# A change to a kernel

A Trainium2 kernel in Tile. Each change is traced through the code before it is run; then its result is given, and at the end why.

## The inputs

From the reference program:

~~~python
D_MODEL = 1024
BATCH = 1
SEQ = 512
DEPTH = 1
DEC_BATCH = 8
DEC_SEQ = 4
PAST_LEN = 4096
PAGE_SIZE = 128
BR_WIDTH = D_MODEL
N_BRANCH = 4
SSD_HEAD_DIM = 64
SSD_HEADS = BR_WIDTH // SSD_HEAD_DIM
SSD_GROUPS = 2
SSD_STATE = 128
SSD_CONV = 4
SSD_CONV_DIM = BR_WIDTH + 2 * SSD_GROUPS * SSD_STATE
S5_GROUP = 16
S5_GROUPS = BR_WIDTH // S5_GROUP
S5_STATE = 64
ML_HEADS = 4
ML_HEAD_DIM = BR_WIDTH // ML_HEADS
MEM_TOKENS = 256
XA_HEADS = 4
XA_HEAD_DIM = BR_WIDTH // XA_HEADS
CHUNK = 64
EPS = 1e-6
IN_SIZES = (BR_WIDTH, SSD_CONV_DIM, SSD_HEADS, BR_WIDTH, BR_WIDTH, BR_WIDTH, BR_WIDTH, BR_WIDTH,
            ML_HEADS, ML_HEADS, BR_WIDTH, BR_WIDTH, BR_WIDTH, BR_WIDTH, N_BRANCH * D_MODEL)
D_IN = sum(IN_SIZES)
kernel_name = 'hybrid_ssd_s5_mlstm_memxattn_step'
_first_inputs = setup_inputs
_narrow_inputs = setup_inputs
~~~

The reference program's inputs, by name, type and shape:

~~~text
x_prompt: float32 [1, 512, 1024]
x_sample: float32 [8, 4, 1024]
mem_prompt: float32 [1, 256, 1024]
cache_mem_k: float32 [1, 8, 256, 4, 256]
cache_mem_v: float32 [1, 8, 256, 4, 256]
state_ssd_conv: float32 [1, 8, 3, 1536]
state_ssd: float32 [1, 8, 16, 64, 128]
state_s5_re: float32 [1, 8, 64, 64]
state_s5_im: float32 [1, 8, 64, 64]
state_mlstm_c: float32 [1, 8, 4, 256, 256]
state_mlstm_n: float32 [1, 8, 4, 256]
state_mlstm_m: float32 [1, 8, 4]
norm_in: float32 [1, 1024]
w_in: float32 [1, 1024, 15896]
b_gate: float32 [1, 4096]
b_igate: float32 [1, 4]
b_fgate: float32 [1, 4]
ssd_conv_w: float32 [1, 4, 1536]
ssd_conv_b: float32 [1, 1536]
ssd_dt_bias: float32 [1, 16]
ssd_a_log: float32 [1, 16]
ssd_d: float32 [1, 16]
ssd_norm: float32 [1, 1024]
s5_a_re: float32 [1, 64, 64]
s5_a_im: float32 [1, 64, 64]
s5_log_dt: float32 [1, 64]
s5_b_re: float32 [1, 64, 64, 16]
s5_b_im: float32 [1, 64, 64, 16]
s5_c_re: float32 [1, 64, 16, 64]
s5_c_im: float32 [1, 64, 16, 64]
s5_d: float32 [1, 1024]
s5_glu_w: float32 [1, 1024, 1024]
s5_glu_b: float32 [1, 1024]
ml_norm: float32 [1, 4, 256]
mem_norm: float32 [1, 1024]
w_mem_kv: float32 [1, 1024, 2048]
w_down: float32 [1, 4, 1024, 1024]
w_out: float32 [1, 1024, 1024]
final_norm: float32 [1024]
~~~

## The kernel

This version passes the check below. Parts that the changes do not touch are left out, as marked.

~~~python
from contextlib import ExitStack
import concourse.bass as bass
import concourse.tile as tile
from concourse import mybir
from concourse.masks import make_identity
from concourse._compat import with_exitstack
F32 = mybir.dt.float32
F32R = mybir.dt.float32r
AF = mybir.ActivationFunctionType
ALU = mybir.AluOpType
AX = mybir.AxisListType
PSUM = bass.MemoryType.PSUM
MUL, ADD, SUB, MAX, MIN = ALU.mult, ALU.add, ALU.subtract, ALU.max, ALU.min
P = 128
D = 1024
TP = 512
NB = 8
TS = 32
NT = TP + TS
HALF = NT // 2
NK = D // P
EPS = 1e-6
NEG = -1.0e30
GSQ = (0.7978845608028654 * 0.044715) ** 0.5
C_Z_SSD, C_XBC, C_DT, C_U, C_Z_S5 = 0, 1024, 2560, 2576, 3600
C_Q, C_K, C_V, C_I, C_F, C_O, C_Z_ML = 4624, 5648, 6672, 7696, 7700, 7704, 8728
C_QX, C_ZX, C_G = 9752, 10776, 11800
@with_exitstack
def hybrid_kernel(ctx: ExitStack, tc: tile.TileContext, I, O):
    nc = tc.nc
    V, G, S, T = nc.vector, nc.gpsimd, nc.scalar, nc.tensor
    dma = nc.sync.dma_start
    cst = ctx.enter_context(tc.tile_pool(name="cst", bufs=1))
    wp = ctx.enter_context(tc.tile_pool(name="wp", bufs=2))
    psg = ctx.enter_context(tc.tile_pool(name="psg", bufs=2, space=PSUM))
    pst = ctx.enter_context(tc.tile_pool(name="pst", bufs=4, space=PSUM))
    def ctile(shape, name, dt=F32):
        return cst.tile(shape, dt, name=name, tag=name)
    def bank(name="bk"):
        return pst.tile([P, 512], F32, name=name, tag="bk")
    def bc(ap, axis, n):
        ap = ap.unsqueeze(axis)
        shape = list(ap.shape)
        shape[axis] = n
        return ap.to_broadcast(shape)
    def copy(eng, out, in_):
        if eng is S:
            S.copy(out, in_)
        else:
            eng.tensor_copy(out, in_)
    def tt(eng, out, a, b, op):
        eng.tensor_tensor(out, a, b, op)
    def stt(out, a, s, b, op0, op1):
        V.scalar_tensor_tensor(out, a, s, b, op0, op1)
    def cmul(e1, e2, outr, outi, ar, ai, br, bi, t1, t2):
        tt(e1, outr, ar, br, MUL)
        tt(e2, t1, ai, bi, MUL)
        tt(e1, outr, outr, t1, SUB)
        tt(e2, outi, ar, bi, MUL)
        tt(e1, t2, ai, br, MUL)
        tt(e2, outi, outi, t2, ADD)
    st0 = ctx.enter_context(ExitStack())
    x0 = st0.enter_context(tc.tile_pool(name="x0", bufs=2, side="right", reuse_waits="tile"))
    def load(w):
        raw = wp.tile([P, NK, P], F32, name="raw", tag="raw", bufs=3)
        dma(raw, w.rearrange("(k p) c -> p k c", p=P))
        return raw
    def wcols(c0):
        return I["w_in"][0][:, c0:c0 + P]
    xn, qraw = [], []
    QL = (2, 3, 4)
    nrow = x0.tile([P, D], F32, name="nrow", tag="nrow", bufs=1)
    for c in range(5):
        xt = x0.tile([P if c < 4 else TS, D], F32, name="xt", tag=f"xt{c}", bufs=1)
        dma(xt, I["x_prompt"][0, c * P:(c + 1) * P, :] if c < 4 else I["x_sample"].rearrange("b t d -> (b t) d"))
        xn.append(xt)
        if c == 0:
            dma(nrow, I["norm_in"].to_broadcast([P, D]))
        if c in QL:
            qraw.append(load(wcols(C_QX + len(qraw) * P)))
    ident = ctile([P, P], "ident")
    make_identity(nc, ident)
# ... lines 83 to 88 left out
    def exp_pow(out, x):
        p = x.shape[0]
        e = ecol[0:p, :]
        while len(e.shape) < len(x.shape):
            e = e.unsqueeze(1)
        tt(G, out, e.to_broadcast(list(x.shape)), x, ALU.pow)
    def rsqrt_col(out, ss, scale):
        p, n = ss.shape
        G.tensor_scalar(out, ss, scale, EPS, MUL, ADD)
        tt(G, out, out, nhalf[0:p, :].to_broadcast([p, n]), ALU.pow)
    mneg = ctile([P, P], "mneg")
# ... lines 100 to 126 left out
    kst = [cst.tile([P, 2, NT], F32R, name=f"kst{q}", tag=f"st{q}") for q in range(4)]
    merged = ctile([P, NK, NT], "merged")
    x2, o2 = (xh, xl), (oh, ol)
    ev = ctx.enter_context(tc.tile_pool(name="ev", bufs=2))
    def halves(t):
        return t.rearrange("p (a t) -> p a t", a=2)
    def unit(w, op, perm=False, raw=None, cols=HALF, nh=2, apart=False, later=False, cuts=None):
        if raw is None:
            raw = load(w)
        hi = wp.tile([P, NK, P], F32R, name="whi", tag="whi")
        lo = wp.tile([P, NK, P], F32R, name="wlo", tag="wlo")
        rv, hv, lv = raw, hi, lo
        if perm:
            rv = raw.rearrange("p k (g c) -> p k g c", c=16)
            hv = hi.rearrange("p k (c g) -> p k g c", g=8)
            lv = lo.rearrange("p k (c g) -> p k g c", g=8)
        S.copy(hv, rv)
        tt(V, lv, rv, hv.bitcast(F32), SUB)
        ps = psg.tile([P, 2, 512], F32, name="pu", tag="pu")
        xhi, xlo = op
        def part(rng):
            for k in range(NK):
                for wt, xt, first in ((hi, xhi, k == 0), (hi, xlo, False), (lo, xhi, False)):
                    last = k == NK - 1 and wt is lo
                    for a in rng:
                        c0, c1 = cuts[a] if cuts else (a * cols, (a + 1) * cols)
                        T.matmul(ps[:, a, 0:c1 - c0], wt[:, k, :], xt[:, k, c0:c1], start=first, stop=last)
        if later:
            return ps, part
        for rng in ([(a,) for a in range(nh)] if apart else (range(nh),)):
            part(rng)
        return ps
    def zgate(pool, c0, tag="zz", bufs=None):
        pu = unit(wcols(c0), x2)
        z = pool.tile([P, NT], F32, name="zz", tag=tag, bufs=bufs)
        S.activation(halves(z), pu[:, :, 0:HALF], AF.Tanh, scale=0.5)
        stt(halves(z), halves(z), 1.0, pu[:, :, 0:HALF], ADD, MUL)
        return z
    def put(hv, lv, v, scale):
        S.activation(hv, v, AF.Copy, scale=scale)
        stt(lv, v, scale, hv.bitcast(F32), MUL, SUB)
    def take(src, scale):
        for i in range(NK):
            put(oh[:, i, :], ol[:, i, :], src[i], scale)
    def gate_down(k, first=False, ahead=2, place=None):
        gq = []
        def gate(i):
            pg = unit(wcols(C_G + k * D + i * P), x2)
            g = place(i) if place else ev.tile([P, NT], F32, name="gt", tag="gt")
            S.activation(halves(g), pg[:, :, 0:HALF], AF.Tanh, scale=0.5, bias=colh("b_gate", k * NK + i))
            gq.append(g)
        for i in range(ahead):
            gate(i)
            yield
        for i in range(NK):
            g = gq[i]
            pd = unit(I["w_down"][0, k][:, i * P:(i + 1) * P], o2)
            if first:
                stt(halves(merged[:, i, :]), halves(g), 1.0, pd[:, :, 0:HALF], ADD, MUL)
            else:
                stt(halves(g), halves(g), 1.0, pd[:, :, 0:HALF], ADD, MUL)
                tt(G, merged[:, i, :], merged[:, i, :], g, ADD)
            yield i + 1
            if i + ahead < NK:
                gate(i + ahead)
                yield
    def step(gen, n=1):
        for _ in range(n):
            next(gen, None)
    early = []
    EC, NE, ECUT = 1, 2, ((0, 256), (256, NT))
    for c in range(5):
        n = P if c < 4 else TS
        sq = x0.tile([P, D], F32, name="sq", tag="sq")
        ss = x0.tile([P, 1], F32, name="ss", tag="ss")
        S.activation(sq[0:n], xn[c], AF.Square, accum_out=ss[0:n])
        r = x0.tile([P, 1], F32, name="r", tag="r")
        rsqrt_col(r[0:n], ss[0:n], 1.0 / D)
        stt(xn[c], xn[c], r[0:n], nrow[0:n], MUL, MUL)
        if c < 4:
# ... lines 207 to 214 left out
            if c == EC:
                for i in range(NE):
                    early.append(unit(None, x2, raw=qraw[i], later=True, cuts=ECUT))
                    early[i][1]((0,))
        else:
# ... lines 220 to 227 left out
    xp0 = xp0c.enter_context(tc.tile_pool(name="xp0", bufs=1, side="left", reuse_waits="tile"))
    rowA = xp0.tile([116, P], F32, name="rowA", tag="rowA")
    r0 = 0
    offs = {}
    for nm, n in (("b_gate", 32), ("mem_norm", 8), ("ssd_conv_w", 48), ("ssd_conv_b", 12),
                  ("ssd_norm", 8), ("s5_glu_b", 8)):
        src = I[nm][0]
# ... lines 235 to 247 left out
    rowB = xp0.tile([40, P], F32, name="rowB", tag="rowB")
# ... lines 249 to 257 left out
    def col(nm, i):
        o = offs[nm] + i
        return colA[:, o:o + 1]
    def colh(nm, i):
        o = offs[nm] + i
        return colH[:, o:o + 1]
    xp0c.close()
    xac = ExitStack()
    xa = xac.enter_context(tc.tile_pool(name="xa", bufs=1, side="right", reuse_waits="tile"))
    krow = [kst[i // 2][:, i % 2, 0:512].rearrange("p (r m) -> p r m", r=2) for i in range(NK)]
    vh, vl = (xa.tile([P, 2, D], F32R, name=n, tag=n) for n in ("vh", "vl"))
    qs = xa.tile([P, 8, TS], F32, name="qxs", tag="qxs")
    zs = xa.tile([P, 8, TS], F32, name="zxs", tag="zxs")
    for i in range(3):
# ... lines 272 to 278 left out
        else:
            pu = unit(wcols(C_QX + i * P), x2, raw=qraw[i])
            S.copy(halves(oh[:, i, :]), pu[:, :, 0:HALF])
            tt(V, halves(ol[:, i, :]), pu[:, :, 0:HALF], halves(oh[:, i, :].bitcast(F32)), SUB)
            V.tensor_copy(qs[:, i, :], pu[:, 1, 240:272])
    xmc = ExitStack()
    xm = xmc.enter_context(tc.tile_pool(name="xm", bufs=1, side="right", reuse_waits="tile"))
    mh = xm.tile([P, NK, 256], F32R, name="mh", tag="mh")
    mlo = xm.tile([P, NK, 256], F32R, name="mlo", tag="mlo")
    xm0c = ExitStack()
    xm0 = xm0c.enter_context(tc.tile_pool(name="xm0", bufs=1, side="right", reuse_waits="tile"))
    for c in range(2):
        xt = xm0.tile([P, D], F32, name="mt", tag="mt", bufs=2)
        dma(xt, I["mem_prompt"][0, c * P:(c + 1) * P, :])
        sc = xm0.tile([P, 2], F32, name="msc", tag="msc")
        sq = xm0.tile([P, D], F32, name="msq", tag="msq")
        S.activation(sq, xt, AF.Square, accum_out=sc[:, 0:1])
# ... lines 296 to 298 left out
        for hb in range(2):
# ... lines 300 to 304 left out
            f = xm0.tile([P, 4, P], F32, name="mf", tag="mf")
# ... lines 306 to 309 left out
    for i in range(3, NK):
        pu = unit(wcols(C_QX + i * P), x2)
        S.copy(halves(oh[:, i, :]), pu[:, :, 0:HALF])
        tt(V, halves(ol[:, i, :]), pu[:, :, 0:HALF], halves(oh[:, i, :].bitcast(F32)), SUB)
        V.tensor_copy(qs[:, i, :], pu[:, 1, 240:272])
    def mem_units():
        for i in range(16):
            pu = unit(I["w_mem_kv"][0][:, i * P:(i + 1) * P], (mh, mlo), cols=256, nh=1)
            src = xm.tile([P, 256], F32, name="vfm", tag="vfm", bufs=2)
            S.copy(src, pu[:, 0, 0:256])
# ... lines 320 to 326 left out
            mo = xm.tile([P, 2, P], F32, name="mo", tag="mo", bufs=2)
# ... lines 328 to 337 left out
    def mtemp(n):
        moff[0] += n
        assert moff[0] <= NK * NT
        return mflat[:, moff[0] - n:moff[0]]
    arow = mtemp(512)[0:32].rearrange("p (i n) -> p i n", i=4)
    bri = mtemp(1024).rearrange("p (r a c) -> p r a c", r=2, c=16)
# ... lines 344 to 351 left out
    for i, nm in enumerate(("re", "im")):
        s5_loads.append((arow[:, i, :], I["s5_a_" + nm][0].rearrange("(a b) n -> a (b n)", b=2)))
        s5_loads.append((bri[:, i], I["s5_b_" + nm][0].rearrange("(a b) n c -> (b n) a c", b=2)))
    for i, nm in enumerate(("re", "im")):
        for b in range(4):
            for g2 in range(2):
                s5_loads.append((crs[i][:, b, g2, :], I["s5_c_" + nm][0].rearrange("(b a h) c n -> b h a c n", b=4, h=2)[b, g2]))
        for q in range(2):
            s5_loads.append((hrs[:, i, q, :], I["state_s5_" + nm][0].rearrange("b (a h) n -> (b a) (h n)", h=2)[q * P:(q + 1) * P, :]))
    mu = mem_units()
    xk = xmc.enter_context(tc.tile_pool(name="xk", bufs=2, side="right", reuse_waits="tile"))
    pacc = pst.tile([P, 512], F32, name="pacc3", tag="bk")
    def scores(b, qm, kts):
        for dt in range(2):
            for h in range(4):
                T.matmul(pacc[32 * h:32 * h + 32, 0:256], qm[:, 2 * h + dt, :], kts[h][:, dt, :],
                         start=b == 0 and dt == 0, stop=b == 7 and dt == 1, tile_position=(0, 32 * h))
    held = None
    for b in range(NB):
        step(mu, 2)
        if held:
            scores(*held)
        qm = xk.tile([P, 8, TS], F32, name="qmx", tag="qmx")
        tt(G, qm, qs, bc(bmask[:, b, :], 1, 8), MUL)
        kb = xk.tile([P, 2, D], F32, name="kb", tag="kb")
# ... lines 377 to 380 left out
        for h in range(4):
            kt_ = xk.tile([P, 2, 256], F32, name="kbt", tag="kbt", bufs=6)
            kts.append(kt_)
            pb = bank("pkt")
            for dt in range(2):
# ... lines 386 to 392 left out
    xv = xac.enter_context(tc.tile_pool(name="xv", bufs=2, side="right", reuse_waits="tile"))
    xp = xac.enter_context(tc.tile_pool(name="xh", bufs=1, side="right", reuse_waits="tile"))
    sc = xv.tile([P, 2], F32, name="xss", tag="xss")
    V.tensor_reduce(sc[:, 0:1], pacc[:, 0:256], AX.X, MAX)
    V.tensor_scalar(sc[:, 0:1], sc[:, 0:1], -1.0 / 16.0, None, MUL)
    ps_ = xv.tile([P, 256], F32, name="pss", tag="pss", bufs=1)
    S.activation(ps_, pacc[:, 0:256], AF.Exp, scale=1.0 / 16.0, bias=sc[:, 0:1], accum_out=sc[:, 1:2])
    V.reciprocal(sc[:, 1:2], sc[:, 1:2])
    V.tensor_scalar(ps_, ps_, sc[:, 1:2], None, MUL)
# ... lines 402 to 404 left out
    pts = xv.tile([P, 2, P], F32, name="pts", tag="pts", bufs=1)
    V.tensor_copy(pts.rearrange("p m t -> p (m t)"), pb[:, 0:256])
    def heads_():
        for h in range(4):
            qrow = slice(2 * h, 2 * h + 2)
            qx = (oh[:, qrow], ol[:, qrow])
            pr_ = xp.tile([P, 4, 256], F32, name="prb", tag="prb", bufs=2)
            sc = xp.tile([P, 8], F32, name="xsc", tag="xsc", bufs=2)
            for hb in range(2):
# ... lines 414 to 422 left out
                for a in range(2):
                    c = 2 * hb + a
                    S.activation(pr_[:, c, :], pb[:, a * 256:(a + 1) * 256], AF.Exp, scale=1.0 / 16.0,
                                 bias=sc[:, c:c + 1], accum_out=sc[:, 4 + c:5 + c])
            V.reciprocal(sc[:, 4:8], sc[:, 4:8])
            for c in range(4):
                V.tensor_scalar(pr_[:, c, :], pr_[:, c, :], sc[:, 4 + c:5 + c], None, MUL)
            ph, pl = (xp.tile([P, 2, TP], F32R, name=n, tag=n) for n in ("ph", "pl"))
# ... lines 431 to 449 left out
    s5 = s5c.enter_context(tc.tile_pool(name="s5", bufs=1, side="left", reuse_waits="tile"))
    NV = 80
    def pt_(shape, name, dt=F32):
        return s5.tile(shape, dt, name=name, tag=name)
# ... lines 454 to 469 left out
    def s5_setup():
# ... lines 471 to 485 left out
        MAGIC = 12582912.0
# ... lines 487 to 573 left out
    pacc = pst.tile([P, 512], F32, name="pacc4", tag="bk")
    def s5_rot(q):
# ... lines 576 to 578 left out
        for m in range(6):
# ... lines 580 to 582 left out
            else:
                ts_ = [s5r.tile([P, 8 * n], F32, name="rt", tag=t) for t in ("sc1", "sc2")]
# ... lines 585 to 588 left out
    for b in range(NB):
        step(hd)
        step(su, 2)
        pm = xv.tile([P, 8, TS], F32, name="pmx", tag="qmx")
        tt(G, pm, pts.rearrange("p m (h t) -> p (m h) t", h=4), bc(bmask[:, b, :], 1, 8), MUL)
        vbs = []
        for m in range(2):
            vb = xv.tile([P, D], F32, name="vb", tag="vb")
            dma(vb, I["cache_mem_v"][0, b, m * P:(m + 1) * P].rearrange("p h d -> p (h d)"))
            vbs.append(vb)
        for m in range(2):
            for h in range(4):
                T.matmul(pacc[32 * h:32 * h + 32, 0:256], pm[:, 4 * m + h, :], vbs[m][:, h * 256:(h + 1) * 256],
                         start=b == 0 and m == 0, stop=b == 7 and m == 1, tile_position=(0, 32 * h))
    step(hd, 16)
    step(su, 4)
    stp = [cst.tile([P, 2, NT], F32, name=f"st{q}", tag=f"st{q}") for q in range(4)]
    stag = [stp[i // 2][:, i % 2] for i in range(NK)]
# ... lines 607 to 609 left out
    os2 = xv.tile([P, 256], F32, name="os2", tag="pss", bufs=1)
    V.tensor_copy(os2, pacc[:, 0:256])
    pb = bank("pxo")
    for dt in range(2):
        T.transpose(pb[:, dt * P:(dt + 1) * P], os2[:, dt * P:(dt + 1) * P], ident)
    yv = xv.tile([P, 8, TS], F32, name="yvx", tag="yvx", bufs=1)
    for dt in range(2):
        tt(V, yv.rearrange("p (h a) t -> p a h t", a=2)[:, dt], pb[:, dt * P:(dt + 1) * P].rearrange("p (h t) -> p h t", h=4),
           zs.rearrange("p (h a) t -> p a h t", a=2)[:, dt], MUL)
    put(oh[:, :, TP:NT], ol[:, :, TP:NT], yv, 0.5)
    xac.close()
    gd = gate_down(3, first=True)
    s5d = s5c.enter_context(tc.tile_pool(name="s5d", bufs=2, space=bass.MemoryType.DRAM))
    s5r = s5c.enter_context(tc.tile_pool(name="s5r", bufs=1, side="right", reuse_waits="tile"))
    kds = [s5d.tile([32, 4, 2, 240], F32, name=f"kd{i}", tag=f"kd{i}", bufs=1) for i in range(2)]
    kz = s5r.tile([P, 2, P], F32, name="kz", tag="kt")
    G.memset(kz, 0.0)
    for kd in kds:
        for a in range(4):
            dma(kd[:, a, :, 0:112], kz[32 * a:32 * a + 32, :, 0:112])
    def s5_in(f):
        pu = unit(wcols(C_U + f * P), x2, perm=True)
        uf = s5r.tile([P, 8, NV], F32, name="uf", tag="uf", bufs=1)
        G.memset(uf[:, 4:8, 0:8], 0.0)
        G.memset(uf[:, 0:4, 72:80], 0.0)
        S.copy(uf[:, :, 8:42], pu[:, 0, 0:272].rearrange("p (k s) -> p s k", s=8))
        S.copy(uf[:, :, 42:72], pu[:, 1, 0:240].rearrange("p (k s) -> p s k", s=8))
        us = pu[:, 1, 240:272].rearrange("p (b t) -> p t b", t=4)
        S.copy(uf[:, 0:4, 0:8], us)
        S.copy(uf[:, 4:8, 72:80], us)
        U = s5r.tile([P, 8, NV], F32, name="U", tag="U", bufs=3)
        ud = s5d.tile([8, P, NV], F32, name="ud", tag="ud")
        dma(ud.rearrange("q p k -> p q k")[:, ::-1], uf)
        dma(U, ud.rearrange("q (c g) k -> (q c) g k", g=8))
        return U
    def s5_mats(f):
        gs = slice(4 * f, 4 * f + 4)
        def e4(a, m):
            return bc(a[:, 0:m, gs].rearrange("p l a -> p a l"), 3, 16)
        bm = s5r.tile([P, 2, 4, 8, 16], F32, name="bm", tag="bm")
        q1 = s5r.tile([P, 4, 9, 16], F32, name="q1", tag="sc1")
        q2 = s5r.tile([P, 4, 9, 16], F32, name="q2", tag="sc2")
        bbrf, bbif = bc(bbr[:, gs, :], 2, 8), bc(bbi[:, gs, :], 2, 8)
        cmul(V, G, bm[:, 0], bm[:, 1], e4(pwr, 8), e4(pwi, 8), bbrf, bbif, q1[:, :, 0:8, :], q2[:, :, 0:8, :])
        cm = s5r.tile([P, 8, 9, 16], F32, name="cm", tag="cm", bufs=2)
        cmv = cm.rearrange("p (a b) l c -> p a b l c", b=2)
        ctrf, ctif = bc(ctr[:, gs, :], 2, 9), bc(cti[:, gs, :], 2, 9)
        q1 = s5r.tile([P, 4, 9, 16], F32, name="q1", tag="sc1")
        q2 = s5r.tile([P, 4, 9, 16], F32, name="q2", tag="sc2")
# ... lines 659 to 663 left out
        q1 = s5r.tile([P, 4, 9, 16], F32, name="q1", tag="sc1")
        q2 = s5r.tile([P, 4, 9, 16], F32, name="q2", tag="sc2")
# ... lines 666 to 670 left out
        bbs = s5r.tile([P, 4, 2, 16], F32, name="bbs", tag="bbs", bufs=2)
        for ri, src in enumerate((bbr, bbi)):
            for g2 in range(2):
                dma(bbs[64 * ri:64 * ri + 64, :, g2, :], src[64 * g2:64 * g2 + 64, gs])
        return bm, cm, bbs
    def s5_mats2(f, bm, cm, bbs):
        bt = s5r.tile([P, 2, 4, P], F32, name="bt", tag="bt")
        for ri in range(2):
            pb = bank("pbt")
            for a in range(4):
                T.transpose(pb[:, a * P:(a + 1) * P], bm[:, ri, a].rearrange("p l c -> p (l c)"), ident)
            S.copy(bt[:, ri].rearrange("p a n -> p (a n)"), pb)
        pk = bank("pk")
        for g2 in range(2):
            for a in range(4):
                T.matmul(pk[32 * a:32 * a + 32, g2 * P:(g2 + 1) * P], bbs[:, a].rearrange("p g c -> p (g c)"),
                         cm[:, 2 * a + g2, 0:8, :].rearrange("p l c -> p (l c)"), start=True, stop=True,
                         tile_position=(0, 32 * a))
        kt = s5r.tile([P, 2, P], F32, name="kt", tag="kt")
        S.copy(kt.rearrange("p g x -> p (g x)"), pk[:, 0:256])
        stt(kt[:, :, 0:16], bc(i16, 1, 2), dcol[:, f:f + 1], kt[:, :, 0:16], MUL, ADD)
        kd = kds[f % 2]
        for a in range(4):
            dma(kd[:, a, :, 112:240], kt[32 * a:32 * a + 32])
        tp = [s5r.tile([P, 4, P], F32, name="tp", tag=f"tp{g2}", bufs=2) for g2 in range(2)]
        for g2 in range(2):
            dma(tp[g2], bass.AP(tensor=kd.tensor, offset=kd.offset + g2 * (16 * 1920 + 240),
                                         ap=[[16, 8], [1920, 16], [480, 4], [1, P]]))
        return bt, cm, tp, ev_[f // 2][:, :, f % 2]
    def s5_scan(f, U, bt, E):
        gs = slice(4 * f, 4 * f + 4)
# ... lines 702 to 709 left out
        gr = s5r.tile([P, 4, 64], F32, name="gr", tag="gr")
        gi = s5r.tile([P, 4, 64], F32, name="gi", tag="gi")
        t1 = s5r.tile([P, 4, 64], F32, name="t1", tag="t1")
        t2 = s5r.tile([P, 4, 64], F32, name="t2", tag="t2")
# ... lines 714 to 723 left out
        hs_ = s5r.tile([P, 8, 73], F32, name="hs", tag="hs")
        hsv = hs_.rearrange("p (a b) k -> p a b k", b=2)
        G.memset(hs_[:, :, 8:9], 0.0)
        t1 = s5r.tile([P, 4, 64], F32, name="t1", tag="t1")
        t2 = s5r.tile([P, 4, 64], F32, name="t2", tag="t2")
        t3 = s5r.tile([P, 4, 64], F32, name="t3", tag="t3")
        t4 = s5r.tile([P, 4, 64], F32, name="t4", tag="t4")
# ... lines 731 to 744 left out
        t1 = s5r.tile([P, NB, 4], F32, name="s1", tag="t1")
        t2 = s5r.tile([P, NB, 4], F32, name="s2", tag="t2")
# ... lines 747 to 749 left out
        tt(V, hni, hni, vv[1][:, :, 64:72].rearrange("p a b -> p b a"), ADD)
        return hs_
    def s5_y(f, U, cm, tp, hs_):
        yj = s5r.tile([P, 8, 72], F32, name="yj", tag="uf")
        for hb in range(2):
            py = bank("py")
            for g4 in range(4):
                g = 4 * hb + g4
                for first, rows in ((True, U), (False, hs_)):
                    for q in range(2):
                        w = tp[g % 2][:, g // 2, 64 * q:64 * q + 64] if first else cm[:, g, 1 + 4 * q:5 + 4 * q, :].rearrange("p l c -> p (l c)")
                        T.matmul(py[64 * q:64 * q + 64, g4 * 72:(g4 + 1) * 72], w, rows[:, g, 0:72], start=first, stop=not first)
            S.copy(yj[:, 4 * hb:4 * hb + 4, :].rearrange("p g k -> p (g k)"), py[:, 0:288])
        yt = s5r.tile([P, 8, 72], F32, name="yt", tag="yt")
        yd = s5d.tile([P, 8, 72], F32, name="yd", tag="yd")
        dma(yd, yj)
        for j in range(8):
            dma(yt[:, j, :], bass.AP(tensor=yd.tensor, offset=yd.offset + j * 16 * 576, ap=[[72, 8], [576, 16], [1, 72]]))
        return yt
    def s5_out(f, yt):
        ga = stag[f]
        parts = ((yt[:, :, 8:72], ga[:, 0:TP].rearrange("p (j k) -> p j k", j=8), ga[:, 0:TP].rearrange("p (k j) -> p j k", j=8)),
                 (yt[:, 0:4, 0:8], ga[:, TP:NT].rearrange("p (t b) -> p t b", t=4), ga[:, TP:NT].rearrange("p (b t) -> p t b", t=4)))
        for y, t, _ in parts:
            S.activation(t, y, AF.Square, scale=GSQ)
            stt(t, t, 0.7978845608028654, y, ADD, MUL)
        S.activation(ga, ga, AF.Tanh)
        for y, t, _ in parts:
            stt(y, t, 1.0, y, ADD, MUL)
        for y, _, o in parts:
            S.copy(o, y)
    us_, yt = [s5_in(0)], None
    mt_ = s5_mats2(0, *s5_mats(0))
    step(gd)
    us_.append(s5_in(1))
    step(gd)
    for f in range(8):
        bt, cm, tp, E = mt_
        hs_ = s5_scan(f, us_[f], bt, E)
        if f < 7:
            ma = s5_mats(f + 1)
        if f > 0:
            s5_out(f - 1, yt)
        step(gd)
        if f < 6:
            us_.append(s5_in(f + 2))
        if f < 7:
            mt_ = s5_mats2(f + 1, *ma)
        step(gd, (0, 1, 1, 1, 1, 0, 1, 1)[f])
        yt = s5_y(f, us_[f], cm, tp, hs_)
        if f % 2 == 0 and f // 2 + 1 in range(1, 4):
            s5_rot(f // 2 + 1)
    s5_out(7, yt)
    ph = bank("pho")
    T.transpose(ph[0:64, 0:P], hp, ident)
    ho = [s5r.tile([P, 4, P], F32, name="ho", tag=t) for t in ("sc1", "sc2")]
    S.copy(ho[0][0:64, 2, :], ph[0:64, 0:P])
    for ri in range(2):
        dma(O[6 + ri][0, 0], ho[0][0:64, 2, 64 * ri:64 * ri + 64])
        pq = bank("phq")
# ... lines 810 to 813 left out
    s5c.close()
    step(gd, 16)
    mid = ctx.enter_context(tc.tile_pool(name="mid", bufs=1, side="right", reuse_waits="tile"))
    def mtile(shape, name, dt=F32):
        return mid.tile(shape, dt, name=name, tag=name)
    AM = mtile([112, NT], "AM", F32R)
# ... lines 820 to 823 left out
    def glu(gl):
        zq = []
        for i in range(2):
            zq.append(zgate(gl, C_Z_S5 + i * P, bufs=2))
            yield
        for i in range(NK):
            pg = unit(I["s5_glu_w"][0][:, i * P:(i + 1) * P], o2)
            sg = gl.tile([P, NT], F32, name="sg", tag="sg")
            S.activation(halves(sg), pg[:, :, 0:HALF], AF.Tanh, scale=0.5, bias=colh("s5_glu_b", i))
            stt(sg, sg, 1.0, zq[i], ADD, MUL)
            tt(G, stag[i], stag[i], sg, MUL)
            yield
            if i < NK - 2:
                zq.append(zgate(gl, C_Z_S5 + (i + 2) * P, bufs=2))
                yield
    with tc.tile_pool(name="sd", bufs=1, side="right", reuse_waits="tile") as sd:
        def dtile(shape, name, dt=F32):
            return sd.tile(shape, dt, name=name, tag=name)
        def head_pair(pool, j):
            hp2 = pool.tile([112, 2, 64], F32R, name="hp2", tag="hp2")
            V.tensor_copy(hp2, bc(eB[:, 2 * j:2 * j + 2], 2, 64))
            return hp2.rearrange("p h q -> p (h q)")
        glp = tc.tile_pool(name="glp", bufs=1, side="left", reuse_waits="tile")
        gl = glp.__enter__()
        gg = glu(gl)
        step(gg, 2)
        raw = wp.tile([P, NK, P], F32, name="raw", tag="raw", bufs=3)
        G.memset(raw, 0.0)
        for d0, c0, n in ((0, C_DT, 16), (32, C_I, 4), (64, C_F, 4)):
            dma(raw[:, :, d0:d0 + n], I["w_in"][0][:, c0:c0 + n].rearrange("(k p) c -> p k c", p=P))
        pu = unit(None, x2, raw=raw)
        bcol = dtile([96, 4], "bcol")
        G.memset(bcol, 0.0)
# ... lines 857 to 863 left out
        BC = dtile([P, 4, NT], "BC")
# ... lines 865 to 869 left out
        AH = dtile([112, NT], "AH", F32R)
        dec = dtile([P, 128], "dec")
        sdpc = ExitStack()
        sdp = sdpc.enter_context(tc.tile_pool(name="sdp", bufs=1, side="right", reuse_waits="tile"))
        TM = sdp.tile([P, 4, P], F32, name="TM", tag="TM")
        btok = sdp.tile([P, 4, 2, P], F32, name="btok", tag="btok")
        cbT = sdp.tile([P, 2, TP], F32, name="cbT", tag="cbT")
        decP = dec[:, 0:64].rearrange("p (c h) -> p c h", c=4)
        decS = dec[:, 64:128].rearrange("p (j b) -> p j b", j=8)
        def rows():
            with tc.tile_pool(name="sx", bufs=1, side="left", reuse_waits="tile") as sx:
                smask = sx.tile([16, NT], F32, name="smask", tag="smask")
# ... lines 882 to 884 left out
                X = sx.tile([96, NT], F32, name="spX", tag="spX")
                e = sx.tile([96, NT], F32, name="spe", tag="spe")
                z = sx.tile([96, NT], F32, name="spz", tag="spz")
                q = sx.tile([96, NT], F32, name="spq", tag="spq")
                sp = sx.tile([96, NT], F32, name="sp", tag="sp")
                V.tensor_scalar(halves(X), pu[0:96, :, 0:HALF], bcol[:, 0:1], bcol[:, 1:2], ADD, MUL)
                irow = sx.tile([4, NT], F32, name="irow", tag="irow")
                S.activation(halves(irow), pu[32:36, :, 0:HALF], AF.Identity, bias=bcol[32:36, 0:1])
                yield
                stt(e, X, -1.0, X, MUL, MIN)
# ... lines 895 to 908 left out
                lfrow = sx.tile([4, NT], F32, name="lfrow", tag="lfrow")
                V.tensor_scalar(lfrow, sp[64:68, :], -1.0, None, MUL)
                RS = sx.tile([P, NT], F32, name="RS", tag="RS")
# ... lines 912 to 916 left out
                la = sx.tile([16, NT], F32, name="la", tag="spX")
                V.tensor_scalar(la, sp[0:16], nega, -1.0, MUL, MUL)
                acs = sx.tile([16, NT], F32, name="acs", tag="acs")
# ... lines 920 to 923 left out
                tl = sx.tile([16, NT], F32, name="tl", tag="spe")
# ... lines 925 to 931 left out
                eacs = sx.tile([16, NT], F32, name="eacs", tag="spz")
                S.activation(eacs, acs, AF.Exp)
                for o, src in ((0, acs), (64, eacs)):
                    S.copy(AH[o:o + 16], src)
                    hs = sx.tile([16, NT], F32, name="hs", tag="spq")
# ... lines 937 to 939 left out
                dd = sx.tile([16, 4, 16], F32, name="dd", tag="dd")
# ... lines 941 to 955 left out
                d0 = sx.tile([4, NT], F32, name="d0", tag="spX")
                d1 = sx.tile([4, NT], F32, name="d1", tag="spe")
                V.tensor_copy(d0, lfrow)
                V.tensor_copy(d1, irow)
                m0 = sx.tile([4, 12], F32, name="m0", tag="m0")
                mt = sx.tile([4, NB], F32, name="mt", tag="mt")
# ... lines 962 to 966 left out
                mrow = sx.tile([4, NT], F32, name="mrow", tag="spz")
                V.tensor_tensor_scan(mrow, d0, d1, 0.0, ADD, MAX)
                yield
                brw = sx.tile([4, NT], F32, name="brw", tag="spq")
# ... lines 971 to 974 left out
                MR = sx.tile([P, NT], F32, name="MR", tag="RS")
                G.memset(MR, 0.0)
                yield
                bs = sx.tile([4, NT], F32, name="bs", tag="sp")
                tt(V, bs, irow, brw, SUB)
                V.tensor_copy(MR[0:4], bs)
                am = sx.tile([4, NT], F32, name="am", tag="spX")
                tt(V, am, brw, mrow, SUB)
                S.activation(MR[96:100], mrow, AF.Exp, scale=-1.0)
                yield
                wi_ = sx.tile([4, NT], F32, name="wi_", tag="irow")
                we = sx.tile([4, NT], F32, name="we", tag="lfrow")
# ... lines 987 to 1000 left out
                dm = sx.tile([4, 12, 4], F32, name="dm", tag="dd")
# ... lines 1002 to 1020 left out
        for _ in range(9):
            step(rw, 2)
            step(gg)
        srp = tc.tile_pool(name="sdr", bufs=2, side="right", reuse_waits="tile")
        sr = srp.__enter__()
        for q in range(3):
            cvr = sr.tile([24, 512], F32, name="cvr", tag="M", bufs=1)
# ... lines 1028 to 1032 left out
        CW = 572
        def conv(ct):
            pu = unit(wcols(C_XBC + ct * P), x2)
            R = sr.tile([P, CW], F32, name="cR", tag="cR")
            G.memset(R[:, 0:3], 0.0)
            S.copy(halves(R[:, 3:3 + NT]), pu[:, :, 0:HALF])
            sv = R[:, 515:571].rearrange("p (b s) -> p b s", s=7)
            V.tensor_copy(sv[:, :, 3:7], pu[:, 1, 240:272].rearrange("p (b t) -> p b t", t=4))
            V.tensor_copy(sv[:, :, 0:3], cvs[:, ct, :].rearrange("p (b t) -> p b t", t=3))
            V.tensor_copy(cgat[:, ct, 0:3], R[:, 512:515])
            V.tensor_copy(cgat[:, ct, 3:27].rearrange("p (b t) -> p b t", t=3), sv[:, :, 4:7])
            y = sr.tile([P, CW], F32, name="cY", tag="cY", bufs=1)
            w = 568
            yw = y[:, 0:w]
            V.tensor_scalar(yw, R[:, 0:w], colh("ssd_conv_w", ct), colh("ssd_conv_b", ct), MUL, ADD)
            for j in range(1, 4):
                stt(yw, R[:, j:j + w], colh("ssd_conv_w", 12 * j + ct), yw, MUL, ADD)
            S.activation(R[:, 0:w], yw, AF.Tanh)
            return R, y
        def samp(t):
            return t[:, 515:571].rearrange("p (b s) -> p b s", s=7)[:, :, 0:4]
        for i in range(4):
            step(gg, 2)
            R, y = conv(8 + i)
            stt(BC[:, i, 0:TP], R[:, 0:TP], 1.0, y[:, 0:TP], ADD, MUL)
            stt(BC[:, i, TP:NT].rearrange("p (b t) -> p b t", t=4), samp(R), 1.0, samp(y), ADD, MUL)
        for g in range(2):
            pb = bank("pbt")
            for c in range(4):
                T.transpose(pb[:, c * P:(c + 1) * P], BC[:, g, c * P:(c + 1) * P], ident)
            S.copy(btok[:, :, g, :], pb.rearrange("p (c n) -> p c n", c=4))
            pb = bank("pcb")
            for c in range(4):
                sl = slice(c * P, (c + 1) * P)
                T.matmul(pb[:, sl], BC[:, g, sl], BC[:, 2 + g, sl], start=True, stop=True)
            V.tensor_copy(cbT[:, g, :], pb)
        step(gg, 16)
        glp.__exit__(None, None, None)
        take(stag, 0.125)
        gd = gate_down(1)
        for j in range(8):
            g = j // 4
            R, y = conv(j)
            x = sr.tile([P, TP], F32, name="xj", tag="xj", bufs=1)
            stt(x, R[:, 0:TP], 1.0, y[:, 0:TP], ADD, MUL)
            stt(xs[:, j, :].rearrange("p (b t) -> p b t", t=4), samp(R), 1.0, samp(y), ADD, MUL)
            zz = zgate(sr, C_Z_SSD + j * P)
            V.tensor_copy(zs[:, j, :], zz[:, TP:NT])
            pb = bank("pxt")
            for c in range(4):
                T.transpose(pb[:, c * P:(c + 1) * P], x[:, c * P:(c + 1) * P], ident)
            xd = sr.tile([P, 4, 2, 64], F32, name="xd", tag="xd", bufs=1)
            xe = sr.tile([P, 4, 2, 64], F32, name="xe", tag="xe", bufs=1)
# ... lines 1086 to 1088 left out
            M = sr.tile([P, 2, TP], F32, name="M", tag="M", bufs=1)
# ... lines 1090 to 1103 left out
            Y = sr.tile([P, TP], F32, name="Y", tag="Y", bufs=1)
# ... lines 1105 to 1108 left out
            SS = sr.tile([P, 4, P], F32, name="SS", tag="SS", bufs=1)
# ... lines 1110 to 1116 left out
            fo = sr.tile([P, P], F32, name="fo", tag="fo")
# ... lines 1118 to 1125 left out
            ea = sr.tile([P, 3 * P], F32, name="ea", tag="ea", bufs=1)
# ... lines 1127 to 1132 left out
            else:
                S.activation(Y, stag[j][:, 0:TP], AF.Square)
                tt(G, sqa[:, 0:TP], sqa[:, 0:TP], Y, ADD)
            step(gd)
        for q in range(3):
            pb = bank("pco")
            for a in range(4):
                T.transpose(pb[0:27, a * P:(a + 1) * P], cgat[:, q * 4 + a, :], ident)
            cvo = sr.tile([27, 512], F32, name="cvo", tag="M", bufs=1)
# ... lines 1142 to 1146 left out
        srp = tc.tile_pool(name="sds", bufs=2, side="right", reuse_waits="tile")
        sr = srp.__enter__()
        mqp = tc.tile_pool(name="mlq", bufs=1, side="left", reuse_waits="tile")
        mq = mqp.__enter__()
        qs, ks, vs = (mq.tile([P, 8, TS], F32, name=n, tag=n) for n in ("qs", "ks", "vs"))
        def ml_qkv(h, dst):
            for t, keep, c0, sc in zip(dst, (qs, ks, vs), (C_Q, C_K, C_V), (1.0, 1.0 / 16.0, 1.0)):
                for dt in range(2):
                    pu = unit(wcols(c0 + h * 256 + dt * P), x2)
                    S.mul(halves(t[:, dt]), pu[:, :, 0:HALF], sc)
                    if dt == 0:
                        yield
                V.tensor_copy(keep[:, 2 * h:2 * h + 2, :], t[:, :, TP:NT])
                yield
        bstk = sr.tile([96, 2, P], F32R, name="bstk", tag="bstk", bufs=1)
        cbs = sr.tile([TS, 2, TS], F32, name="cbs", tag="cbs", bufs=1)
        for g in range(2):
# ... lines 1164 to 1166 left out
            bf = sr.tile([TS, P], F32, name="bf", tag="bf", bufs=1)
# ... lines 1168 to 1172 left out
        Ms = sr.tile([TS, 16, TS], F32, name="Ms", tag="Ms", bufs=1)
# ... lines 1174 to 1181 left out
        xds = sr.tile([TS, 16, 64], F32, name="xds", tag="xds", bufs=1)
        xeh = sr.tile([96, 8, P], F32R, name="xeh", tag="xeh", bufs=1)
        for hb in range(2):
# ... lines 1185 to 1189 left out
            xef = sr.tile([TS, 8, 64], F32, name="xef", tag="rsc", bufs=1)
# ... lines 1191 to 1196 left out
        pacc = pst.tile([P, 512], F32, name="pacc", tag="bk")
        qkv = [mq.tile([P, 2, NT], F32, name=n, tag=n) for n in ("qh", "kh", "vh")]
        qg = ml_qkv(0, qkv)
        def old_states(b, cmk, sT):
            for qd in range(4):
                T.matmul(pacc[32 * qd:32 * qd + 32, 0:256], cmk[:, qd // 2, :],
                         sT[:, 2 * qd:2 * qd + 2, :].rearrange("p a n -> p (a n)"), start=b == 0, stop=b == 7,
                         tile_position=(0, 32 * qd))
        held = None
        for b in range(NB):
            step(gd)
            if b > 1:
                step(qg)
            if held:
                old_states(*held)
            bm = sr.tile([96, 2, P], F32R, name="bmk", tag="bmk")
            V.tensor_scalar(bm, bstk.bitcast(F32), brow[:, b:b + 1], None, MUL)
            cmk = sr.tile([P, 2, TS], F32, name="cmk", tag="cmk")
            tt(V, cmk, BC[:, 2:4, TP:NT], bc(bmask[:, b, :], 1, 2), MUL)
            sos = []
            sT = sr.tile([P, 8, P], F32, name="sT", tag="sT", bufs=1)
            for hb in range(2):
                so = sr.tile([P, 4, P], F32, name="so", tag="so", bufs=3)
                dma(so, I["state_ssd"][0, b, 8 * hb:8 * hb + 8].rearrange("(j h) q n -> (h q) j n", h=2))
                sos.append(so)
                pb = bank("pso")
                for a in range(4):
# ... lines 1224 to 1235 left out
        py = bank("pys")
        for qd in range(4):
            yis = sr.tile([TS, 4, 64], F32, name="yis", tag="bmk")
            tt(V, yis, pacc[32 * qd:32 * qd + 32, 0:256].rearrange("p (h q) -> p h q", h=4),
               bc(TMs[:, 96 + 4 * qd:100 + 4 * qd], 2, 64), MUL)
            for j in (2 * qd, 2 * qd + 1):
                o = py[:, j * TS:(j + 1) * TS]
                a = 2 * (j % 2)
                T.matmul(o, yis[:, a:a + 2, :].rearrange("p h q -> p (h q)"), ident[0:TS, 0:TS], start=True, stop=False)
                for h2 in range(2):
                    T.matmul(o[64 * h2:64 * h2 + 64], xds[:, 2 * j + h2, :], Ms[:, 2 * j + h2, :], start=False, stop=True)
        ys = sr.tile([P, 8, TS], F32, name="ys", tag="ys", bufs=1)
        tt(V, ys, xs, bc(colB[:, 32:40], 2, TS), MUL)
# ... lines 1249 to 1253 left out
        V.tensor_reduce(sqa[:, TP:NT], ys.rearrange("p j t -> p t j"), AX.X, ADD)
        step(gd, 17)
        step(qg, 6)
        gd = gate_down(0)
        step(gd, 2)
        pb = bank("pss")
        for c in range(5):
            n = P if c < 4 else TS
            T.matmul(pb[0:n, c:c + 1], sqa[:, c * P:c * P + n], ones[:, 0:1], start=True, stop=True)
        rc = sr.tile([P, 5], F32, name="rc", tag="rc", bufs=1)
# ... lines 1264 to 1270 left out
        rsc = sr.tile([P, NT], F32, name="rsc", tag="rsc", bufs=1)
# ... lines 1272 to 1279 left out
    mlp = tc.tile_pool(name="mls", bufs=1, side="right", reuse_waits="tile")
    ml = mlp.__enter__()
    os_, zs2 = (ml.tile([P, 8, TS], F32, name=n, tag=n) for n in ("os", "zs2"))
    nfin = ml.tile([P, 8], F32, name="nfin", tag="nfin")
    CE = 258
    with tc.tile_pool(name="mlr", bufs=1, side="right", reuse_waits="tile") as mr:
        for h in range(4):
            qh, kh, vh = qkv
            if h < 3:
                qkv = [(mq if h % 2 else mr).tile([P, 2, NT], F32, name=n, tag=n) for n in ("qh", "kh", "vh")]
# ... lines 1290 to 1294 left out
            W = mr.tile([P, TP], F32, name="W", tag="W")
# ... lines 1296 to 1305 left out
            Wh, Wl = (mr.tile([P, TP], F32R, name=n, tag=n) for n in ("Wh", "Wl"))
            S.copy(Wh, W)
            tt(V, Wl, W, Wh.bitcast(F32), SUB)
            num = mr.tile([P, 4, CE], F32, name="num", tag="num")
            cc = None
            for c in range(4):
# ... lines 1312 to 1316 left out
                kth, ktl = (mr.tile([P, 256], F32R, name=n, tag=n, bufs=2) for n in ("kth", "ktl"))
                vth, vtl = (mr.tile([P, CE], F32R, name=n, tag=n, bufs=2) for n in ("vth", "vtl"))
# ... lines 1319 to 1333 left out
                cn = mr.tile([P, 2, CE], F32, name="cc", tag="cc", bufs=2)
# ... lines 1335 to 1344 left out
            V.tensor_copy(nfin[:, 2 * h:2 * h + 2], cc[:, :, 256])
            step(qg, 6)
            den = mr.tile([P, 4], F32, name="den", tag="den")
            stt(den, num[:, :, 256], -1.0, num[:, :, 256], MUL, MAX)
# ... lines 1349 to 1352 left out
            to = mr.tile([P, 2, NT], F32, name="to", tag="to")
            sq = mr.tile([P, TP], F32, name="sqm", tag="sqm")
            for dt in range(2):
                pu = unit(wcols(C_O + h * 256 + dt * P), x2)
                S.activation(halves(to[:, dt]), pu[:, :, 0:HALF], AF.Tanh, scale=0.5)
                V.tensor_copy(os_[:, 2 * h + dt, :], to[:, dt, TP:NT])
                pb = bank("pht")
# ... lines 1360 to 1365 left out
                else:
                    s2 = mr.tile([P, TP], F32, name="sq2", tag="W")
# ... lines 1368 to 1372 left out
            rc = mr.tile([P, 4], F32, name="rcm", tag="rcm")
# ... lines 1374 to 1384 left out
    with tc.tile_pool(name="mss", bufs=1, side="right", reuse_waits="tile") as ms:
        def stile(shape, name, dt=F32):
            return ms.tile(shape, dt, name=name, tag=name)
# ... lines 1388 to 1390 left out
        kf = ms.tile([TS, 4, 256], F32, name="kf", tag="km")
# ... lines 1392 to 1433 left out
        pacc = pst.tile([P, 512], F32, name="pacc2", tag="bk")
        for b in range(NB):
            qm = ms.tile([P, 8, TS], F32, name="qm", tag="qm", bufs=2)
            tt(G, qm, qs, bc(bmask[:, b, :], 1, 8), MUL)
            km = ms.tile([96, D], F32R, name="km", tag="km")
            V.tensor_scalar(km, k3.bitcast(F32), brow[:, b:b + 1], None, MUL)
            cbs_ = []
            for hb in range(2):
                cb = ms.tile([P, 4, CE], F32, name="cb", tag="cb", bufs=5)
                dma(cb[:, :, 0:256], I["state_mlstm_c"][0, b, 2 * hb:2 * hb + 2].rearrange("h (a p) e -> p (h a) e", p=P))
                V.tensor_copy(cb[:, :, 256], nold[:, b, 4 * hb:4 * hb + 4])
                cbs_.append(cb)
            for dt in range(2):
                for h in range(4):
# ... lines 1448 to 1479 left out
        S.activation(hv, hf, AF.Square, accum_out=sc[:, 1:2])
# ... lines 1481 to 1486 left out
        for h in range(4):
            tt(V, stp[h][:, :, TP:NT], ph[:, 0:256].rearrange("p (d h t) -> p h d t", d=2, h=4)[:, h], zs2[:, 2 * h:2 * h + 2], MUL)
        step(gd, 17)
        gsl = [mq.tile([P, 2, NT], F32, name="g" + n, tag=n) for n in ("qh", "kh", "vh")]
        gd = gate_down(2, ahead=8, place=lambda i: ev.tile([P, NT], F32, name="gt", tag="gt") if i < 2 else gsl[i // 2 - 1][:, i % 2])
        step(gd, 8)
    mlp.__exit__(None, None, None)
    take(stag, 0.25)
    fop = tc.tile_pool(name="fml", bufs=1, side="right", reuse_waits="tile")
    mlo = fop.__enter__().tile([P, NK, NT], F32R, name="mlo", tag="mlo")
    mhi = [cst.tile([P, 2, NT], F32R, name=f"mh{q}", tag=f"st{q}") for q in range(4)]
    for i in gd:
        if i:
            put(mhi[(i - 1) // 2][:, (i - 1) % 2], mlo[:, i - 1], merged[:, i - 1, :], 0.5)
    mqp.__exit__(None, None, None)
    with tc.tile_pool(name="fo", bufs=1, side="right", reuse_waits="tile") as fo:
        slots = []
        for n in ("xh", "xl", "oh", "ol"):
            t = cst.tile([P, 4, NK, P], F32R, name="w" + n, tag=n)
            slots += [t[:, q] for q in range(4)]
        fg = fo.tile([P, D], F32, name="fg", tag="fg")
        dma(fg, I["final_norm"].rearrange("(o d) -> o d", o=1).to_broadcast([P, D]))
        xrb, xr4, xra = (fo.tile([P, n, D], F32, name=f"xr{n}", tag=t) for n, t in ((2, "xrb"), (1, "xr4"), (2, "xra")))
        xfb, xf4 = (fo.tile([P, n, D], F32, name=f"xf{n}", tag=t) for n, t in ((2, "xfb"), (1, "xf4")))
        def rows_of(io, c):
            return io[0][0, c * P:(c + 1) * P, :] if c < 4 else io[1].rearrange("b t d -> (b t) d")
        for t, c0, n in ((xrb, 2, 2), (xr4, 4, 1), (xra, 0, 2)):
            for c in range(n):
                dma(t[:, c] if c0 < 4 else t[0:TS, c], rows_of((I["x_prompt"], I["x_sample"]), c0 + c))
        ss = fo.tile([P, 5, NK], F32, name="fss", tag="fss")
        G.memset(ss, 1.0)
        sc = fo.tile([P, 5], F32, name="fsc", tag="fsc")
        def product(t0, t1, i):
# ... lines 1520 to 1525 left out
            pu = psg.tile([P, 2, 512], F32, name="pu", tag="pu")[:, 0, 0:w]
# ... lines 1527 to 1530 left out
            o = fo.tile([P, 288], F32, name="of", tag="of", bufs=2)
            copy(V, o[:, 0:P], pu[:, 0:P])
            copy(V, o[:, P:w], pu[:, P:w])
            return o
        def finish(t0, groups, i, o):
            end = t0 == 0 and i == NK - 1
            cols = slice(i * P, (i + 1) * P)
            for c0, c1, xr, xf in groups:
# ... lines 1539 to 1544 left out
                for c in range(c0, c1):
                    sq = fo.tile([P, P], F32, name="fsq", tag="fsq", bufs=4)
                    S.activation(sq[0:n], xr[0:n, c - c0, cols], AF.Square, accum_out=ss[0:n, c, i:i + 1])
                tt(V if end else G, xf[0:n, :, cols], v, bc(fg[0:n, cols], 1, c1 - c0), MUL)
        def norm_out(groups):
# ... lines 1550 to 1552 left out
            for h in (slice(0, 512), slice(512, D)):
                for g0, g1, _, xf in groups:
                    n = P if g1 < 5 else TS
                    for c in range(g0, g1):
                        v = xf[0:n, c - g0, h]
                        if c % 2:
                            S.activation(v, v, AF.Copy, scale=sc[0:n, c:c + 1])
                        else:
                            V.tensor_scalar(v, v, sc[0:n, c:c + 1], None, MUL)
# ... lines 1562 to 1564 left out
        for i in range(2 * NK):
# ... lines 1566 to 1569 left out
            if i == NK:
                norm_out(groups)
                groups = ((0, 2, xra, fo.tile([P, 2, D], F32, name="xf0", tag="xrb")),)
# ... lines 1573 to 1576 left out
_INS = ['x_prompt', 'x_sample', 'mem_prompt', 'cache_mem_k', 'cache_mem_v', 'state_ssd_conv', 'state_ssd',
        'state_s5_re', 'state_s5_im', 'state_mlstm_c', 'state_mlstm_n', 'state_mlstm_m', 'norm_in', 'w_in',
        'b_gate', 'b_igate', 'b_fgate', 'ssd_conv_w', 'ssd_conv_b', 'ssd_dt_bias', 'ssd_a_log', 'ssd_d',
        'ssd_norm', 's5_a_re', 's5_a_im', 's5_log_dt', 's5_b_re', 's5_b_im', 's5_c_re', 's5_c_im', 's5_d',
        's5_glu_w', 's5_glu_b', 'ml_norm', 'mem_norm', 'w_mem_kv', 'w_down', 'w_out', 'final_norm']
_OUTS = [((1, 512, 1024), 'float32'), ((8, 4, 1024), 'float32'), ((1, 1, 256, 4, 256), 'float32'),
# ... lines 1583 to 1587 left out
def kernel(**inputs):
# ... lines 1589 to 1592 left out
    from concourse.bass_utils import run_bass_kernel_spmd as _run
    nc = _bacc.Bacc("TRN2", target_bir_lowering=False, num_devices=1)
    arrays, ins, outs = {}, {}, []
    for name in _INS:
        a = _np.ascontiguousarray(inputs[name])
        arrays[f"in_{name}_dram"] = a
        ins[name] = nc.dram_tensor(f"in_{name}_dram", a.shape, _mybir.dt.from_np(a.dtype), kind="ExternalInput").ap()
    for i, (shape, dtype) in enumerate(_OUTS):
        dt = _mybir.dt.from_np(_np.dtype(dtype))
        outs.append(nc.dram_tensor(f"out_{i}_dram", shape, dt, kind="ExternalOutput").ap())
    with _tile.TileContext(nc, schedule_with_timeline_sim=True) as tc:
        hybrid_kernel(tc, ins, outs)
    r = _run(nc, [arrays], core_ids=[0])
    return tuple(r.results[0][f"out_{i}_dram"] for i in range(len(_OUTS)))
~~~

## The check

Each version is built for the chip and then run in the instruction-level simulator with its race detector on. The run must end, and the outputs must be finite and agree with the reference within bounds. A version can fail by a data race, a semaphore race, a deadlock, NaN or inf, wrong values, a read of memory that it has not written, or a refusal by the build. The simulator fills memory that was never written with NaN and refuses most reads of bytes that still belong to an earlier tile. Tile gives a tile its slot at its first write; tiles of one tag take their slots in the order in which the code first writes them, while other ready work may be reordered; a deadlock over slots is found when the kernel is built. The race detector takes semaphore waits and drains, with what follows from them, as order. Queue order serves between TensorE's matmuls and transposes, except in the row-tile case below; on another engine it does not order a compute instruction's write after an earlier compute instruction's read, whatever the distance. It also counts as data races, when nothing orders them, two engines on one PSUM bank and 32-partition quadrant, reads included; two matmuls from different row tiles of one tiling mode into one bank and quadrant; and two Pool instructions in which different Q7 cores both read or both write the same 16 partitions, the cores being counted from each operand's start partition. A wait on an engine's compute instruction covers its earlier compute instructions. Most reads of SBUF or PSUM bytes last written under another tensor's name are refused, padding included.

## Change 1, to the kernel above

~~~diff
--- before.py
+++ after.py
@@ -168,9 +168,14 @@
     def take(src, scale):
         for i in range(NK):
             put(oh[:, i, :], ol[:, i, :], src[i], scale)
-    def gate_down(k, first=False, ahead=2, place=None):
+    def gate_down(k, first=False, ahead=2, place=None, kept=None):
         gq = []
         def gate(i):
+            if kept is not None:
+                g = ev.tile([P, NT], F32, name="gt", tag="gt")
+                dma(g, kept[i])
+                gq.append(g)
+                return
             pg = unit(wcols(C_G + k * D + i * P), x2)
             g = place(i) if place else ev.tile([P, NT], F32, name="gt", tag="gt")
             S.activation(halves(g), pg[:, :, 0:HALF], AF.Tanh, scale=0.5, bias=colh("b_gate", k * NK + i))
@@ -190,6 +195,13 @@
             if i + ahead < NK:
                 gate(i + ahead)
                 yield
+    def gate_keep(k, kept):
+        for i in range(NK):
+            pg = unit(wcols(C_G + k * D + i * P), x2)
+            g = ev.tile([P, NT], F32, name="gt", tag="gt")
+            S.activation(halves(g), pg[:, :, 0:HALF], AF.Tanh, scale=0.5, bias=colh("b_gate", k * NK + i))
+            dma(kept[i], g)
+            yield
     def step(gen, n=1):
         for _ in range(n):
             next(gen, None)
@@ -618,7 +630,10 @@
            zs.rearrange("p (h a) t -> p a h t", a=2)[:, dt], MUL)
     put(oh[:, :, TP:NT], ol[:, :, TP:NT], yv, 0.5)
     xac.close()
-    gd = gate_down(3, first=True)
+    gd = gate_down(3, first=True, ahead=1)
+    gdr = ctx.enter_context(tc.tile_pool(name="gdr", bufs=1, space=bass.MemoryType.DRAM))
+    kept = [gdr.tile([P, NT], F32, name=f"gk{i}", tag=f"gk{i}") for i in range(NK)]
+    gk = gate_keep(1, kept)
     s5d = s5c.enter_context(tc.tile_pool(name="s5d", bufs=2, space=bass.MemoryType.DRAM))
     s5r = s5c.enter_context(tc.tile_pool(name="s5r", bufs=1, side="right", reuse_waits="tile"))
     kds = [s5d.tile([32, 4, 2, 240], F32, name=f"kd{i}", tag=f"kd{i}", bufs=1) for i in range(2)]
@@ -795,6 +810,7 @@
             us_.append(s5_in(f + 2))
         if f < 7:
             mt_ = s5_mats2(f + 1, *ma)
+        step(gk)
         step(gd, (0, 1, 1, 1, 1, 0, 1, 1)[f])
         yt = s5_y(f, us_[f], cm, tp, hs_)
         if f % 2 == 0 and f // 2 + 1 in range(1, 4):
@@ -1069,7 +1085,7 @@
         step(gg, 16)
         glp.__exit__(None, None, None)
         take(stag, 0.125)
-        gd = gate_down(1)
+        gd = gate_down(1, kept=kept)
         for j in range(8):
             g = j // 4
             R, y = conv(j)
~~~

### Trace

**Step 1. The diff in order.**
- `gate_down` gains `kept=None`. With it set, `gate(i)` takes an `ev` tile of tag `gt`, loads it with `dma(g, kept[i])`, appends it and returns.
- New generator `gate_keep(k, kept)`: per `i`, one `unit` (tags `raw`, `whi`, `wlo`, and `pu` in PSUM), one `gt` tile, a Tanh, `dma(kept[i], g)`, and a yield.
- Branch 3 becomes `gate_down(3, first=True, ahead=1)`. Pool `gdr` (DRAM, bufs=1) holds eight tiles `gk0` to `gk7` of `[P, NT]`. `gk = gate_keep(1, kept)`.
- `step(gk)` goes into the `f` loop after `s5_mats2`.
- Branch 1 becomes `gate_down(1, kept=kept)`.

**Step 2. Does branch 3 still finish with `ahead=1`?** Its yields are 1 for `gate(0)`, 8 in the loop and 7 for `gate(1)` to `gate(7)`, which makes 16. The calls are 2 before the loop, 8 of `step(gd)` in it, and 0+1+1+1+1+0+1+1 = 6, which is also 16.

By hand (g = gate, pd = down product):
- before the loop: g0, then pd0
- f=0: g1
- f=1: pd1, then g2
- f=2: pd2, g3
- f=3: pd3, g4
- f=4: pd4, g5
- f=5: pd5
- f=6: g6, pd6
- f=7: g7, pd7

Every `gq[i]` exists before the loop reads it, since `gate(i + ahead)` with ahead 1 follows pd(i). The later `step(gd, 16)` only runs out the generator, well before `take(stag, 0.125)` rewrites `oh` and `ol`.

**Step 3. Do two `gt` slots suffice?** `ev` has bufs=2. In the loop `step(gk)` stands between the two `gd` steps, so the tiles are first written in the order g0, g1, k0, k1, g2, k2, g3, k3, g4, k4, g5, k5, g6, k6, g7, k7.
- k0 (f=0) comes while g1 is live. g0 was consumed by pd0 before the loop, so one slot is available.
- k1 (f=1) comes after pd1 has consumed g1. The other slot holds k0 until its store is done.
- f=4 opens with pd4 consuming g4, so k4 can go in.
- f=6: g6 goes in, pd5 having been issued at f=5; k6 takes a slot whose k5 store needs nothing from later code. pd6 then frees g6.
- f=7: g7, k7, then pd7.

Each tile's second predecessor in this list has its last reader earlier in the code, so neither rotation nor a free list can wait on later code. With the old `ahead=2`, two gates would have been held while k asked for a third slot. The change to 1 closes that.

**Step 4. PSUM and weight slots for the added units.** Each `gate_keep` unit's `pu` is read by the Tanh right after, as in `gate`, and that Tanh needs only a `gt` slot (step 3). No `pu` is held across a yield. `raw` is released by the copy and the subtraction in `unit`. Could the store on the sync queue block the loads that feed it? `dma(kept[i], g)` waits for the Tanh, whose weight load stands earlier in the code; nothing it needs stands behind it. No circle forms. The pools own 4 banks (`psg`) and 4 (`pst`), unchanged.

**Step 5. Are the kept values those branch 1 needs?** `gate_keep(1, ...)` uses `wcols(C_G + 1 * D + i * P)` and `colh("b_gate", 8 + i)` with `scale=0.5`; the old `gate` with k=1 used exactly these. `x2` is still the normalised input there: the branch-3 gates around it read it, and `zgate` reads it afterwards. `halves(g)` covers 2 × 272 = 544 columns, hence the whole tile, and the store writes all of `kept[i]` at 128 × 544 × 4 = 278,528 bytes. No rounding is added, as both sides are F32.

**Step 6. Is every `kept[i]` written before it is read?** `step(gk)` is unconditional over f = 0 to 7, and each `next` completes one `i` including its `dma`. So 0 to 7 are all stored. The reads start in the `j` loop, after `s5c.close()`. The Trainium skill's DMA page says a DMA that reads an earlier DMA's bytes must wait for the full completion semaphore, queue order being no substitute. Here both ends name the same DRAM tile `kept[i]`, for which Tile draws the read-after-write dependency and emits that wait. The round trip `dma(yd, yj)` then a read of `yd` has the same form.

**Step 7. Lifetime of `gdr`.** It is entered on `ctx` and stays open to the end. `s5d`, the other DRAM pool printed nearby, opens after it and closes first with `s5c`, so the nesting holds. It takes no SBUF. Names `gk0` to `gk7` are separate tags, so bufs=1 shares nothing among them.

**Step 8. Branch 1 with loads.** The two gates ahead fill both `gt` slots, as before. By then k6 and k7 have been stored and g7 consumed. `stt(halves(g), ...)` updates the loaded tile, and `tt(G, merged...)` reads it; both are SBUF operands for Pool, and `g` is written by the load in full first. Yields remain 2+8+6 = 16, against 8 steps in `j`, 8 in `b`, then `step(gd, 17)`. Cross-engine waits between the load, VectorE and Pool come from Tile's tracking of the tile.

**Step 9. Does the earlier pd0 spoil scratch in `merged`?** `mtemp` carves `mflat`, whose bound `NK * NT` matches `merged`. pd0 now writes columns 0 to 543 before `f=0`, where formerly it came inside f=0. Those columns hold `arow` (0 to 511) and the first 32 of `bri`. All `step(su, ...)` calls precede `gd`, so reads in `s5_setup` stand earlier in code and become waits. In the moved window lie `s5_in(1)`, `s5_scan(0)` and `s5_mats(1)`; their printed lines use `pwr`, `bbr`, `ctr` and the like, not `arow` or `bri`. pd5 and pd6 also move earlier: pd5 from f=6 to f=5, pd6 from f=7 to f=6. The definitions of `mflat`, the later scratch and parts of `s5_scan`, `s5_mats`, `s5_rot` are left out, so this cannot be read fully; no printed line shows a read after the write.

**Step 10. Forecast.** No fault is found on the printed lines. The riskiest new access is the `gt` tile of `gate_keep` sharing two slots with branch 3; `ahead=1`, with pd1 run before k1, closes it. Next is the DRAM read of `kept[i]`, closed by the eight unconditional `step(gk)` calls and Tile's dependency. What remains open is the left-out scratch of step 9. The version is expected to pass.

Verdict before the run: it passes the check (chance of passing: 87 in 100).

### Result

The version passed the check. It also gave the right result on a Trainium2 chip.

## Why change 1 passed

A near version produced NaN or inf:

~~~text
NonfiniteError: gk0_2944 has 69632 nan elements, 100%
~~~

From that version to this one:

~~~diff
--- before.py
+++ after.py
@@ -811,4 +811,5 @@
         if f < 7:
             mt_ = s5_mats2(f + 1, *ma)
+        step(gk)
         step(gd, (0, 1, 1, 1, 1, 0, 1, 1)[f])
         yt = s5_y(f, us_[f], cm, tp, hs_)
~~~

The easiest place to break is the filling of `kept`. `gk = gate_keep(1, kept)` only creates a generator; its `dma(kept[i], g)` runs once per `next`. The line that keeps it right is `step(gk)`, unconditional in the `for f in range(8)` loop: eight calls, eight stores, all before `gate_down(1, kept=kept)` starts `dma(g, kept[i])`.

The near version differs by that one line. Its message names `gk0_2944` with 69632 nan elements, 100%. Since P * NT = 128 × 544 = 69632, the whole first tile was never written. The deciding rule comes from the check as stated: the simulator fills never-written memory with NaN. A chip would likely load whatever that DRAM held (not run).

With the stores present, both ends name the same tile `kept[i]`, so Tile orders load after store. The Trainium skill's DMA page asks for a wait on the first DMA's completion, queue order being insufficient.

The added `gt` tiles fit two slots because `ahead=1` leaves at most one branch-3 gate unconsumed when `step(gk)` asks for its slot. The passing run supports that.

The trace in hindsight. The forecast was right. Step 6 decided it: eight unconditional `step(gk)` calls, one store each, the very line the near version lacks. The recounts hold: 16 yields and 16 calls, 278,528 bytes, and the `gt` order of step 3.

Step 9 is false where it says "In the moved window lie `s5_in(1)`, `s5_scan(0)` and `s5_mats(1)`". `us_.append(s5_in(1))` stands before the second `step(gd)` in both versions, so of these three only `s5_scan(0)` and `s5_mats(1)` were overtaken by pd0.

The column positions of `arow` and `bri` there rest on the left-out start of `moff` and definition of `mflat`. The pass settles that doubt for this check, and the reported correct chip run agrees.

To carry over. When a change moves work into a generator that fills DRAM tiles for a later reader, count the `next` calls against the tiles and check that all of them precede the first load.
